# A change to a kernel

A Trainium2 kernel in raw Bass for eight cores. Each change is traced through the code before it is run; then its result is given, and at the end why.

## The inputs

From the reference program:

~~~python
D_MODEL = 2048
BATCH = 4
SEQ = 2048
DEPTH = 1
DEC_BATCH = 128
DEC_SEQ = 1
N_META = 16
D_SSD = D_MODEL
SSD_HEADDIM = 64
SSD_HEADS = D_SSD // SSD_HEADDIM
SSD_GROUPS = 4
SSD_STATE = 128
SSD_CONV = 4
D_SC = D_MODEL
SC_CONV = 3
CHUNK = 128
EPS = 1e-5
D_GN = SSD_GROUPS * SSD_STATE
D_XBC = D_SSD + 2 * D_GN
D_MIX = D_SSD + D_SC
SPLITS = (D_SSD, D_SSD + D_XBC, D_SSD + D_XBC + SSD_HEADS,
          D_SSD + D_XBC + SSD_HEADS + D_SC, D_SSD + D_XBC + SSD_HEADS + 2 * D_SC,
          D_SSD + D_XBC + SSD_HEADS + 3 * D_SC)
D_IN_PROJ = D_SSD + D_XBC + SSD_HEADS + 4 * D_SC
def setup_inputs(seed: int = 0) -> dict:
    key = jax.random.key(seed)
    ks = jax.random.split(key, 20)
    f32 = jnp.float32
    x_prompt = jax.random.normal(ks[0], (BATCH, SEQ, D_MODEL), f32)
    x_sample = jax.random.normal(ks[1], (DEC_BATCH, DEC_SEQ, D_MODEL), f32)
    state_ssm = 0.1 * jax.random.normal(ks[2], (DEPTH, DEC_BATCH, SSD_HEADS, SSD_HEADDIM, SSD_STATE), f32)
    state_ssd_conv = jax.random.normal(ks[3], (DEPTH, DEC_BATCH, SSD_CONV - 1, D_XBC), f32)
    state_short_conv = jax.random.normal(ks[4], (DEPTH, DEC_BATCH, SC_CONV - 1, D_SC), f32)
    meta_tokens = jax.random.normal(ks[5], (N_META, D_MODEL), f32)
    norm_w = 1.0 + 0.02 * jax.random.normal(ks[6], (DEPTH, D_MODEL), f32)
    w_in = jax.random.normal(ks[7], (DEPTH, D_MODEL, D_IN_PROJ), f32) * D_MODEL ** -0.5
    conv_ssd_w = jax.random.normal(ks[8], (DEPTH, SSD_CONV, D_XBC), f32) * SSD_CONV ** -0.5
    conv_ssd_b = 0.02 * jax.random.normal(ks[9], (DEPTH, D_XBC), f32)
    dt0 = jnp.exp(jax.random.uniform(ks[10], (DEPTH, SSD_HEADS), f32) * (math.log(0.1) - math.log(0.001)) + math.log(0.001))
    dt_bias = dt0 + jnp.log(-jnp.expm1(-dt0))
    a_log = jnp.log(jax.random.uniform(ks[11], (DEPTH, SSD_HEADS), f32, 1.0, 16.0))
    d_skip = 1.0 + 0.1 * jax.random.normal(ks[12], (DEPTH, SSD_HEADS), f32)
    ssd_norm_w = 1.0 + 0.02 * jax.random.normal(ks[13], (DEPTH, D_SSD), f32)
    conv_sc_w = jax.random.normal(ks[14], (DEPTH, SC_CONV, D_SC), f32) * SC_CONV ** -0.5
    sc_norm_w = 1.0 + 0.02 * jax.random.normal(ks[15], (DEPTH, D_SC), f32)
    w_out = jax.random.normal(ks[16], (DEPTH, D_MIX, D_MODEL), f32) * D_MIX ** -0.5
    final_norm_w = 1.0 + 0.02 * jax.random.normal(ks[17], (D_MODEL,), f32)
    return {"x_prompt": x_prompt, "x_sample": x_sample, "state_ssm": state_ssm,
            "state_ssd_conv": state_ssd_conv, "state_short_conv": state_short_conv,
            "meta_tokens": meta_tokens, "norm_w": norm_w, "w_in": w_in, "conv_ssd_w": conv_ssd_w,
            "conv_ssd_b": conv_ssd_b, "dt_bias": dt_bias, "a_log": a_log, "d_skip": d_skip,
            "ssd_norm_w": ssd_norm_w, "conv_sc_w": conv_sc_w, "sc_norm_w": sc_norm_w,
            "w_out": w_out, "final_norm_w": final_norm_w}
~~~

## The kernel

This version passes the check below. Parts that the changes do not touch are left out, as marked.

~~~python
import numpy as np
from contextlib import ExitStack
import concourse.bass as bass
import concourse.mybir as mybir
from concourse.bass_utils import run_bass_kernel_spmd
F32 = mybir.dt.float32
BF16 = mybir.dt.bfloat16
AF = mybir.ActivationFunctionType
ALU = mybir.AluOpType
AX = mybir.AxisListType
D = 2048
NE = 1056
HALO0, OWN0 = 16, 32
# ... lines 14 to 17 left out
HALVES = [(32, 544), (544, 1056)]
# ... lines 19 to 23 left out
        self.value, self.after = 0, {}
# ... lines 25 to 27 left out
        self.after[key] = self.value
# ... lines 29 to 32 left out
        self.after[key] = self.value
        return self.handle, 16
    def at(self, *key):
        return self.handle, (self.known[self.name][key] if self.known else 1)
# ... lines 37 to 52 left out
        for (c0, c1) in spans:
# ... lines 54 to 60 left out
def build(known=None):
# ... lines 62 to 88 left out
    JOBS, BLOCKS, OF_JOB, BANK_BEFORE, SLOT, SLOT_BEFORE = jobs_and_blocks()
    JP, JX, JZ, JS = 0, 20, 44, 60
# ... lines 91 to 93 left out
    with ExitStack() as es:
        E = es.enter_context
        def sig(name):
            s = Sig(E(nc.semaphore(name)), name, known)
            sigs[name] = s
            return s
        def sb(name, shape, dt):
            return E(nc.sbuf_tensor("s_" + name, shape, dt))
# ... lines 102 to 107 left out
        d_scr, d_copy, d_fin = sig("d_scr"), sig("d_copy"), sig("d_fin")
        d_rows = [sig("d_rows%d" % b) for b in range(2)]
        d_wout = [sig("d_wout%d" % b) for b in range(2)]
        d_res = [sig("d_res%d" % b) for b in range(9)]
        d_y = sig("d_y")
        bar = sig("bar")
# ... lines 114 to 119 stand in the diff
        pe_buf, act_buf, dve_buf = sig("pe_buf"), sig("act_buf"), sig("dve_buf")
        pe_rows, act_rows = sig("pe_rows"), sig("act_rows")
        pe_ssd, act_ssd, dve_ssd, pool_ssd = sig("pe_ssd"), sig("act_ssd"), sig("dve_ssd"), sig("pool_ssd")
        pe_smp, act_smp, dve_smp = sig("pe_smp"), sig("act_smp"), sig("dve_smp")
        pe_sum, act_sq = sig("pe_sum"), sig("act_sq")
        act_gate, dve_gate = sig("act_gate"), sig("dve_gate")
# ... lines 126 to 136 left out
        post_t = sb("post", [128, 24, NE], BF16)
        post = [post_t[:, ct, :] for ct in range(24)]
# ... lines 139 to 142 left out
        gi = sb("gi", [128, 16896], BF16)
        gbc = gi[:, 0:4096].bitcast(F32)
        hnb = [gi[:, 12288 + 2048 * b:14336 + 2048 * b] for b in range(2)]
# ... lines 146 to 156 stand in the diff
        Sb = sb("Sb", [128, 2048], BF16)
        hnTP = post_t[:, 8:24, :]
        St = [post_t[:, 16 + 4 * k:20 + 4 * k, :].rearrange("p a b -> p (a b)").bitcast(F32)[:, 0:2048]
              .rearrange("p (j n) -> p j n", j=16) for k in range(2)]
        cm = sb("cm", [128, 512], F32)
# ... lines 162 to 171 stand in the diff
        dtb_bc, alog_bc = hvec[:, 0:32], hvec[:, 32:64]
        a_bc = sb("a_bc", [128, 32], F32)
        wdt = sb("wdt", [128, 16, 32], BF16)
        dtP = sb("dtP", [128, 8, 32], F32)
        dtaP = sb("dtaP", [128, 8, 32], F32)
        dtO, dtaO = dtP, dtaP
# ... lines 178 to 185 stand in the diff
        svraw = sb("svraw", [128, 16, 16, 3], F32)
        svacc = sb("svacc", [128, 48], F32)
        tsb = sb("tsb", [128, 16, 16], F32)
        xlastP = sb("xlastP", [128, 24, 3], F32)
# ... lines 190 to 196 stand in the diff
        rs16 = sb("rs16", [128, 2, 16], F32)
        smp_f = sb("smp_f", [128, 2048], F32)
        xin = [gi[:, 4096 + 4096 * b:8192 + 4096 * b].bitcast(F32) for b in range(2)] + [Sf, smp_f]
        BtokP = smp_f[:].bitcast(BF16).rearrange("p (c n) -> p c n", c=8)
        xddP = [post[4 + b][:, 0:1024] for b in range(2)]
        sxp = smp_f[:, 0:384].rearrange("p (a b) -> p a b", a=24)
        decx, dtx, xdts, ysT = [smp_f[:, 384 + 256 * i:640 + 256 * i].rearrange("p (a b) -> p a b", a=16) for i in range(4)]
# ... lines 204 to 210 left out
        jrow = Sb
# ... lines 212 to 215 left out
        def bank(i):
# ... lines 217 to 226 stand in the diff
            return cvec[:, 96 + ct:97 + ct]
# ... lines 228 to 299 left out
        def dt_pe(e, batch):
            src, tok0 = (hnTP, 0) if batch == "P" else (hnT, OWN0)
# ... lines 302 to 312 left out
        def dt_dve_sum(e, batch):
            e.wait_ge(*pe_dt.at(batch))
            e.wait_ge(*dve_init.at("a"))
            for n, (R, dt, dta, sums) in enumerate(dt_places(batch)):
                w = sums.shape[1]
                e.tensor_tensor(out=dt[0:R], in0=sums, in1=dtb_bc[0:R, :].unsqueeze(1).to_broadcast([R, w, 32]), op=ALU.add).then_inc(*dve_dt("sum", batch, n))
        def dt_act(e, batch):
            places = dt_places(batch)
            for n, (R, dt, dta, sums) in enumerate(places):
                e.wait_ge(*dve_dt.at("sum", batch, n))
                e.activation(out=dt[0:R], in_=dt[0:R], func=AF.Exp).then_inc(*act_dt("exp", batch, n))
            for n, (R, dt, dta, sums) in enumerate(places):
                e.wait_ge(*act_dt.at("exp", batch, n))
                e.activation(out=dt[0:R], in_=dt[0:R], func=AF.Ln, bias=1.0).then_inc(*act_dt("ln", batch, n))
        def dt_dve(e, batch):
            for n, (R, dt, dta, sums) in enumerate(dt_places(batch)):
                w = sums.shape[1]
                e.wait_ge(*act_dt.at("ln", batch, n))
                if batch == "P":
# ... lines 332 to 344 stand in the diff
                e.wait_ge(*pe_mm.at(OF_JOB[SLOT_BEFORE[j]][-1]))
            e.dma_start(out=Wp[:, 2048 * s:2048 * (s + 1)], in_=w_cols[col_tile(col)]).then_inc(*d_w[s].dma(j))
        def proj_steps_pe(e, n):
            j, kind, c0, c1, bk = BLOCKS[n]
            s, src = SLOT[j], (hnTP if kind == "P" else hnT)
# ... lines 350 to 378 left out
        def conv_evict_act(e, j, n):
            _, kind, c0, c1, bk = BLOCKS[n]
            rb, ct = j % 2, JOBS[j][1]
# ... lines 382 to 387 left out
        def conv_tap_act(e, j):
            ct, rb = JOBS[j][1], j % 2
# ... lines 390 to 401 left out
        def conv_dve(e, j):
            ct, rb = JOBS[j][1], j % 2
# ... lines 404 to 460 left out
        def btok_act(e, j):
            e.wait_ge(*pe_pre.at("turned", j))
            e.copy(out=BtokP[:, :, 128 * j:128 * (j + 1)], in_=turned).then_inc(*act_pre("btok", j))
# ... lines 464 to 481 left out
        def first_act(e, j):
            ct = JOBS[j][1]
            e.wait_ge(*pe_pre.at("state", j))
            e.copy(out=Sf[:, 128 * ct:128 * (ct + 1)], in_=bank(5)[:, 0:128]).then_inc(*act_pre("first", j))
            if j == JX - 1:
                e.wait_ge(*act_pre.at("first", j))
                e.copy(out=Sb[:], in_=Sf[:]).then_inc(*act_pre("sb"))
        BUFS = [("x", scv[:, i, 1536 * h:1536 * (h + 1)], 12, i, h) for i in range(3) for h in range(2)]
        BUFS += [("v", ssc[:, i, :], 16, i, 0) for i in range(2)]
        def buffers_sp(e, r):
            kind, src, n, i, h = BUFS[r]
# ... lines 493 to 496 left out
            e.dma_start(out=xin[r % 2][0:16, 0:128 * n], in_=src).then_inc(*d_xin[r % 2].dma("buf", r))
# ... lines 498 to 500 left out
        def buffers_pe(e, r):
            kind, src, n, i, h = BUFS[r]
            pv = bank(7)[:, 0:16 * n].rearrange("p (j t) -> p j t", j=n)
            e.wait_ge(*d_xin[r % 2].at("buf", r))
# ... lines 505 to 511 stand in the diff
        def buffers_act(e, r):
            kind, src, n, i, h = BUFS[r]
            pv = bank(7)[:, 0:16 * n].rearrange("p (j t) -> p j t", j=n)
            e.wait_ge(*pe_buf.at(r))
            if kind == "x":
                e.copy(out=sraw[:, 12 * h:12 * (h + 1), :, i], in_=pv).then_inc(*act_buf(r))
            else:
# ... lines 519 to 661 stand in the diff
            if i < 7:
                e.wait_ge(*dve_ssd.at("add", i, 3))
                e.copy(out=Sb[:], in_=Sf[:]).then_inc(*act_ssd("sb", i))
            yield
        def ssd_mt_dve(e, i, g):
            c0 = chunk(i)[0]
            ab = g % 2
# ... lines 669 to 729 stand in the diff
            for q in range(4):
                if q >= 2:
                    e.wait_ge(*act_ssd.at("fin", q - 2))
                for j in range(4 * q, 4 * q + 4):
                    ins = e.transpose(out=bank(5 + q % 2)[:, 128 * (j % 4):128 * (j % 4 + 1)], in_=Sf[:, 128 * j:128 * (j + 1)], identity=identf)
                ins.then_inc(*pe_ssd("fin", q))
        def fin_act(e):
            for q in range(4):
                e.wait_ge(*pe_ssd.at("fin", q))
                e.copy(out=stgf[:, 512 * q:512 * (q + 1)], in_=bank(5 + q % 2)).then_inc(*act_ssd("fin", q))
# ... lines 740 to 779 stand in the diff
            k = b % 2
# ... lines 781 to 786 left out
            e.dma_start(out=Bc[k], in_=scr[b:b + 1, :].to_broadcast([128, 1024])).then_inc(*d_bc[k].dma(b))
        def bctok_sp(e):
            e.wait_ge(*act_smp.at("bc", 1))
            e.dma_start(out=scr, in_=bctok[0:16, :]).then_inc(*d_scr.dma())
            e.wait_ge(*d_scr.at())
        def smp_sp(e):
            e.wait_ge(*dve_ssd.at("add", 7, 3))
# ... lines 794 to 822 left out
        def z_copy_act(e, n):
            j, kind, c0, c1, bk = BLOCKS[n]
# ... lines 825 to 838 left out
        def zn_act(e, k):
            if 0 <= k < 32:
                half, i = k // 16, k % 16
                c0, c1 = HALVES[half]
# ... lines 843 to 849 left out
        def zn_pe(e, k):
            if 0 <= k < 32:
                half, i = k // 16, k % 16
# ... lines 853 to 856 left out
        def zn_dve(e, k):
            if k in (15, 31):
                half = k // 16
                c0, c1 = 512 * half, 512 * (half + 1)
                e.wait_ge(*pe_zn.at(k))
                e.tensor_scalar(out=rstz[:, c0:c1], in0=bank(7), scalar1=1.0 / D, scalar2=EPS, op0=ALU.mult, op1=ALU.add).then_inc(*dve_zn("mean", half))
# ... lines 863 to 865 left out
            elif 38 <= k < 54:
                i = k - 38
                e.wait_ge(*dve_zn.at("rstd"))
                e.scalar_tensor_tensor(out=post[i][:, OWN0:NE], in0=post[i][:, OWN0:NE], scalar=cvec[:, 120 + i:121 + i],
                                       in1=rstz, op0=ALU.mult, op1=ALU.mult).then_inc(*dve_zn("tile", i))
        def sc_square_act(e, f):
            for half, (c0, c1) in enumerate(HALVES):
# ... lines 873 to 885 stand in the diff
                e.activation(out=acc[1][:, c0:c1], in_=acc[1][:, c0:c1], func=AF.Sqrt).then_inc(*act_norm("root", half))
        def sc_norm_dve(e):
            e.wait_ge(*dve_gate.at("sc", OF_JOB[JS + 63][2]))
            for half, (c0, c1) in enumerate(HALVES):
                e.wait_ge(*pe_sum.at(15, half))
                e.tensor_scalar(out=acc[1][:, c0:c1], in0=bank(5 + half), scalar1=1.0 / D, scalar2=EPS, op0=ALU.mult, op1=ALU.add).then_inc(*dve_norm("mean", half))
            for half, (c0, c1) in enumerate(HALVES):
                e.wait_ge(*act_norm.at("root", half))
                e.reciprocal(out=acc[1][:, c0:c1], in_=acc[1][:, c0:c1]).then_inc(*dve_norm("rstd", half))
        def sc_norm_tile_dve(e, f):
            if f == 0:
                e.wait_ge(*dve_norm.at("rstd", 1))
            e.scalar_tensor_tensor(out=ysc[f][:, OWN0:NE], in0=ysc[f][:, OWN0:NE], scalar=cvec[:, 184 + f:185 + f],
                                   in1=acc[1][:, OWN0:NE], op0=ALU.mult, op1=ALU.mult).then_inc(*dve_norm("tile", f))
        def c_act(e, j, n):
            _, kind, c0, c1, bk = BLOCKS[n]
# ... lines 902 to 909 left out
        def h_dve(e, j, n):
            _, kind, c0, c1, bk = BLOCKS[n]
# ... lines 912 to 1113 left out
            e.tensor_tensor(out=oa, in0=oa, in1=bank(n % 6)[0:R, 0:width], op=ALU.add).then_inc(*dve_out("sum", p, ti))
# ... lines 1115 to 1147 left out
        def tensor_program(e):
# ... lines 1149 to 1160 left out
            for j in range(2, JZ):
# ... lines 1162 to 1165 left out
                if j <= JX + 1:
                    turn_pe(e, j - 2)
                if 7 <= j <= JX + 2:
                    state_pe(e, j - 3)
                if 2 <= j <= 18 and j % 2 == 0:
# ... lines 1171 to 1181 stand in the diff
                        next(gate, None)
            fin_pe(e)
            for j in range(JS, JS + 64):
                for b, n in enumerate(OF_JOB[j]):
# ... lines 1186 to 1195 left out
        def scalar_program(e):
            e.wait_ge(*d_cm.at())
            e.copy(out=identb[:], in_=identf).then_inc(*act_init("consts"))
            for t in range(8):
                hn_act(e, t)
                if t:
                    hn_act_out(e, t - 1)
# ... lines 1203 to 1212 stand in the diff
                        dt_act(e, "P")
                    conv_evict_act(e, j, OF_JOB[j][1])
# ... lines 1215 to 1218 left out
                if j == 3:
# ... lines 1220 to 1246 stand in the diff
                    z_silu_act(e, 2 * i + 1)
            fin_act(e)
            steps = smp_steps_act(e)
            for j in range(JS, JS + 64):
                kind, f = JOBS[j][0], JOBS[j][1]
                for b, n in enumerate(OF_JOB[j]):
# ... lines 1253 to 1276 left out
        def vector_program(e):
# ... lines 1278 to 1289 left out
            for j in range(JP, JZ):
# ... lines 1291 to 1296 left out
                if j == 26:
# ... lines 1298 to 1303 stand in the diff
            sconv_dve(e)
# ... lines 1305 to 1401 left out
    triL = np.triu(np.ones((128, 128), np.float32))
    triU = np.tril(np.ones((128, 128), np.float32), -1)
# ... lines 1404 to 1438 left out
        b, half = c // 2, c % 2
# ... lines 1440 to 1465 left out
        b, half = c // 2, c % 2
# ... lines 1467 to 1478 left out
~~~

## The check

Each version is built for the chip and then run in the instruction-level simulator with its race detector on. The run must end, and the outputs must be finite and agree with the reference within bounds. A version can fail by a data race, a semaphore race, a deadlock, NaN or inf, wrong values, a read of memory that it has not written, or a refusal by the build. The simulator fills memory that was never written with NaN and refuses most reads of bytes that still belong to an earlier tile.

## Change 1, to the kernel above

~~~diff
--- before.py
+++ after.py
@@ -114,6 +114,7 @@
         act_init, dve_init = sig("act_init"), sig("dve_init")
         act_hn, dve_hn, pe_tr = sig("act_hn"), sig("dve_hn"), sig("pe_tr")
         act_dt, dve_dt, pe_dt = sig("act_dt"), sig("dve_dt"), sig("pe_dt")
+        pe_sums, act_sums, dve_sums = sig("pe_sums"), sig("act_sums"), sig("dve_sums")
         pe_mm, act_ev, dve_ev = sig("pe_mm"), sig("act_ev"), sig("dve_ev")
         act_conv, dve_conv = sig("act_conv"), sig("dve_conv")
         pe_pre, act_pre, dve_pre = sig("pe_pre"), sig("act_pre"), sig("dve_pre")
@@ -146,11 +147,12 @@
         decT = [gi[:, 4160 + 1024 * b:5184 + 1024 * b].rearrange("p (r l) -> p r l", r=8) for b in range(2)]
         MT = [gi[:, 6208 + 1024 * b:7232 + 1024 * b].rearrange("p (r l) -> p r l", r=8) for b in range(2)]
         CTe = [gi[:, 512 * b:512 * (b + 1)].rearrange("p (r l) -> p r l", r=4) for b in range(4)]
-        CBm = gi[:, 9216:9728].rearrange("p (g l) -> p g l", g=4)
-        xdt = gi[:, 9728:11776]
-        xdd = gi[:, 11776:13824]
-        Btok = gi[:, 13824:14336]
-        zraw = [gi[:, 14336:16448].bitcast(F32), gi[:, 2048:4160].bitcast(F32)]
+        Eb = [gi[:, 8256 + 512 * b:8768 + 512 * b].rearrange("p (r l) -> p r l", r=4) for b in range(2)]
+        CBm = gi[:, 9280:9792].rearrange("p (g l) -> p g l", g=4)
+        xdt = gi[:, 9792:11840]
+        xdd = gi[:, 11840:13888]
+        Btok = gi[:, 13888:14400]
+        zraw = [gi[:, 14400:16512].bitcast(F32), gi[:, 2048:4160].bitcast(F32)]
         ysc_t = gi[:, 0:16896].rearrange("p (f t) -> p f t", f=16)
         ysc = [ysc_t[:, f, :] for f in range(16)]
         Sf = sb("Sf", [128, 2048], F32)
@@ -162,10 +164,9 @@
         identf, triL, triU, onesf = cm[:, 0:128], cm[:, 128:256], cm[:, 256:384], cm[:, 384:512]
         identb = sb("identb", [128, 128], BF16)
         onesb = sb("onesb", [128, 128], BF16)
-        triLb = sb("triLb", [128, 128], BF16)
-        dth_all = sb("dth_all", [128, 8, 2, 32], BF16)
-        penb = sb("penb", [128, 128], BF16)
-        negacs = sb("negacs", [128, 32], F32)
+        negacs = sb("negacs", [128, 8, 32], F32)
+        halo_f = sb("halo_f", [128, 2, 32], F32)
+        sel3 = sb("sel3", [96, 32], BF16)
         sq16 = sb("sq16", [128, 2, 16, 16], F32)
         cvec = sb("cvec", [128, 216], F32)
         hvec = sb("hvec", [128, 128], F32)
@@ -178,8 +179,6 @@
         dtH = sb("dtH", [16, 2, 32], F32)
         dtS = sb("dtS", [16, 2, 32], F32)
         sm = sb("sm", [128, 8, 32], F32)
-        eacs = sb("eacs", [128, 32], BF16)
-        eacsT = sb("eacsT", [32, 128], BF16)
         ss = sb("ss", [128, 8], F32)
         sxraw = sb("sxraw", [128, 24, 16], F32)
         sraw = gi[:, 12288:15360].bitcast(F32).rearrange("p (a b c) -> p a b c", a=24, b=16)
@@ -190,7 +189,10 @@
         xlastE = sb("xlastE", [128, 24, 3], F32)
         vlast = sb("vlast", [128, 16, 2], F32)
         szs = sb("szs", [128, 16, 16], F32)
-        sqb = [sb("sqb%d" % b, [128, 512], BF16) for b in range(2)]
+        sq_b = sb("sq_b", [128, 1024], BF16)
+        sqb = [sq_b[:, 512 * b:512 * (b + 1)] for b in range(2)]
+        acsT3 = sq_b[0:96, :].rearrange("p (c l) -> p c l", c=8)
+        cd_all = tsb[:].rearrange("p a b -> p (a b)").rearrange("p (c h) -> p c h", c=8)
         dAT = sb("dAT", [32, 2, 16], F32)
         ysn = sb("ysn", [128, 32, 16], BF16)
         junk = sb("junk", [128, 128], F32)
@@ -217,10 +219,8 @@
             return ps[:, 512 * i:512 * (i + 1)]
         def bank_bf(i):
             return ps[:, 512 * i:512 * (i + 1)].bitcast(BF16)
-        b1bf = bank_bf(1)
         xtok_ps = ps[:, 1024:2048].bitcast(BF16).rearrange("p (c t) -> p c t", c=16)
-        btok_ps = bank_bf(0)[:, 0:512].rearrange("p (g t) -> p g t", g=4)
-        sm_ps = bank(1)[:, 128:224]
+        btok_ps = bank_bf(1)[:, 0:512].rearrange("p (g t) -> p g t", g=4)
         def cw(i, ct):
             return cvec[:, 24 * i + ct:24 * i + ct + 1]
         def cb_(ct):
@@ -332,13 +332,51 @@
                     e.tensor_scalar(out=dt[0:R], in0=dt[0:R], scalar1=hvec[:, 64:65], scalar2=None, op0=ALU.mult).then_inc(*dve_dt("mask"))
                     e.wait_ge(*dve_dt.at("mask"))
                 e.tensor_tensor(out=dta[0:R], in0=dt[0:R], in1=a_bc[0:R, :].unsqueeze(1).to_broadcast([R, w, 32]), op=ALU.mult).then_inc(*dve_dt("dta", batch, n))
-            if batch == "O":
-                e.wait_ge(*dve_dt.at("dta", "O", 0))
-                e.tensor_copy(out=dth_all[:, :, 0, :], in_=dtaO[:]).then_inc(*dve_dt("high"))
-                e.wait_ge(*dve_dt.at("high"))
-                e.tensor_copy(out=sm[:], in_=dth_all[:, :, 0, :]).then_inc(*dve_dt("high32"))
-                e.wait_ge(*dve_dt.at("high32"))
-                e.tensor_tensor(out=dth_all[:, :, 1, :], in0=dtaO[:], in1=sm[:], op=ALU.subtract).then_inc(*dve_dt("low"))
+        acs3 = gi[:, 0:768].rearrange("p (c r) -> p c r", c=8)
+        acr = gi[:, 1024:1536].bitcast(F32).rearrange("p (c h) -> p c h", c=8)
+        sums7 = bank(7)[:, 0:256].rearrange("p (c h) -> p c h", c=8)
+        def sums_pe(e, part):
+            flat = dtaO[:].rearrange("p c h -> p (c h)")
+            if part == 0:
+                e.wait_ge(*dve_dt.at("dta", "O", 2))
+                e.matmul(bank(7)[:, 0:256], lhsT=triU, rhs=flat, start=True, stop=True)
+                e.matmul(bank(7)[:, 256:512], lhsT=onesf, rhs=flat, start=True, stop=True).then_inc(*pe_sums(part))
+            elif part == 1:
+                e.wait_ge(*act_sums.at("total"))
+                e.matmul(bank(7)[:, 0:256], lhsT=triL, rhs=flat, start=True, stop=True)
+                e.matmul(bank(7)[0:16, 256:288], lhsT=triU[0:16, 0:16], rhs=dtH[:, 1, :], start=True, stop=True)
+                e.matmul(bank(7)[:, 288:320], lhsT=onesf[0:16, :], rhs=dtH[:, 1, :], start=True, stop=True).then_inc(*pe_sums(part))
+            else:
+                e.wait_ge(*dve_sums.at("low"))
+                e.wait_ge(*act_sums.at("htotal"))
+                for c in range(8):
+                    ins = e.transpose(out=bank_bf(7)[0:96, 128 * c:128 * (c + 1)], in_=acs3[:, c, :], identity=identb[:])
+                ins.then_inc(*pe_sums(part))
+        def sums_act(e, part):
+            e.wait_ge(*pe_sums.at(part))
+            if part == 0:
+                e.activation(out=sm[:], in_=sums7, func=AF.Exp).then_inc(*act_sums("end"))
+                e.activation(out=cd_all, in_=bank(7)[:, 256:512].rearrange("p (c h) -> p c h", c=8), func=AF.Exp).then_inc(*act_sums("total"))
+            elif part == 1:
+                e.activation(out=negacs[:], in_=sums7, func=AF.Copy, scale=-1.0).then_inc(*act_sums("negacs"))
+                e.activation(out=halo_f[0:16, 0, :], in_=bank(7)[0:16, 256:288], func=AF.Exp).then_inc(*act_sums("hend"))
+                e.activation(out=halo_f[:, 1, :], in_=bank(7)[:, 288:320], func=AF.Exp).then_inc(*act_sums("htotal"))
+            else:
+                e.copy(out=acsT3, in_=bank_bf(7)[0:96, :].rearrange("p (c l) -> p c l", c=8)).then_inc(*act_sums("acsT3"))
+        def sums_dve(e, part):
+            if part == 0:
+                e.wait_ge(*act_sums.at("end"))
+                e.tensor_tensor(out=sm[:], in0=sm[:], in1=dtO[:], op=ALU.mult).then_inc(*dve_sums("w2"))
+            else:
+                e.wait_ge(*act_sums.at("htotal"))
+                e.tensor_tensor(out=halo_f[0:16, 0, :], in0=halo_f[0:16, 0, :], in1=dtH[:, 0, :], op=ALU.mult).then_inc(*dve_sums("hw2"))
+                e.tensor_scalar(out=acr, in0=negacs[:], scalar1=-1.0, scalar2=None, op0=ALU.mult).then_inc(*dve_sums("acs"))
+                for k, name in enumerate(("high", "mid", "low")):
+                    e.wait_ge(*dve_sums.at("acs" if k == 0 else "rest%d" % k))
+                    e.tensor_copy(out=acs3[:, :, 32 * k:32 * k + 32], in_=acr).then_inc(*dve_sums(name))
+                    if k < 2:
+                        e.wait_ge(*dve_sums.at(name))
+                        e.tensor_tensor(out=acr, in0=acr, in1=acs3[:, :, 32 * k:32 * k + 32], op=ALU.subtract).then_inc(*dve_sums("rest%d" % (k + 1)))
         def w_pool(e, j):
             s, col = SLOT[j], JOBS[j][2]
             if SLOT_BEFORE[j] is not None:
@@ -505,7 +543,7 @@
             if r >= 1:
                 e.wait_ge(*act_buf.at(r - 1))
             else:
-                e.wait_ge(*dve_dt.at("sum", "O", 2))
+                e.wait_ge(*act_sums.at("acsT3"))
             for j in range(n):
                 ins = e.transpose(out=pv[:, j, :], in_=xin[r % 2][0:16, 128 * j:128 * (j + 1)], identity=identf[0:16, 0:16])
             ins.then_inc(*pe_buf(r))
@@ -519,143 +557,111 @@
                 e.copy(out=svraw[:, :, :, i], in_=pv).then_inc(*act_buf(r))
         def chunk(i):
             if i < 0:
-                return HALO0, 16, dtH[:, 0, :], dtH[:, 1, :]
-            return OWN0 + 128 * i, 128, dtO[:, i, :], dtaO[:, i, :]
-        def quarter(g, hh):
-            qq = 2 * g + hh
-            return qq % 4, (0 if qq % 2 == 0 else 2), (1 if qq % 2 == 0 else 3)
+                return HALO0, 16, dtH[:, 0, :], halo_f[0:16, 0, :], halo_f[:, 1, :]
+            return OWN0 + 128 * i, 128, dtO[:, i, :], sm[:, i, :], cd_all[:, i, :]
+        STATE_BANK = (0, 1, 4, 5)
         def ssd_seg_pe(e, i, g):
-            dth = dth_all[:, i, :, :]
-            for r in range(8):
-                h = 8 * g + r
-                outp = bank(4 + r // 4)[:, 128 * (r % 4):128 * (r % 4 + 1)]
-                if r % 4 == 0:
-                    if g == 0 and i >= 0:
-                        e.wait_ge(*dve_ssd.at("add", i - 1, 3))
-                    if g >= 1:
-                        e.wait_ge(*act_ssd.at("dec", i, g - 1, r // 4))
-                for hl in range(2):
-                    e.matmul(outp, lhsT=dth[:, hl, h:h + 1].to_broadcast([128, 128]), rhs=triLb[:], start=(hl == 0), stop=False)
-                ins = e.matmul(outp, lhsT=identb[:], rhs=penb[:], start=False, stop=True)
-                if r % 4 == 3:
-                    ins.then_inc(*pe_ssd("seg", i, g, r // 4))
-        def ssd_cte_pe(e, i, g):
-            for hh in range(2):
-                cbi, eb, yb = quarter(g, hh)
-                if (g, hh) == (0, 0):
-                    e.wait_ge(*act_ssd.at("btok", i))
-                if (g, hh) == (0, 1):
-                    e.wait_ge(*dve_ssd.at("xdt", i))
-                if g >= 1:
-                    e.wait_ge(*dve_ssd.at("cte", i, g - 1, hh))
-                for r4 in range(4):
-                    h = 8 * g + 4 * hh + r4
-                    ins = e.matmul(bank(eb)[:, 128 * r4:128 * (r4 + 1)], lhsT=identb[0:32, h:h + 1].to_broadcast([32, 128]),
-                                   rhs=eacsT[:], start=True, stop=True)
-                ins.then_inc(*pe_ssd("e", i, g, hh))
+            for half in range(2):
+                if g == 0 and i == 0:
+                    e.wait_ge(*act_sums.at("acsT3"))
+                if g == 0:
+                    e.wait_ge(*dve_ssd.at("add", i - 1, 2 + half))
+                else:
+                    e.wait_ge(*act_ssd.at("dec", i, g - 1, half))
+                for r in range(4):
+                    h = 8 * g + 4 * half + r
+                    ins = e.matmul(bank(4 + half)[:, 128 * r:128 * (r + 1)], lhsT=sel3[:, h:h + 1].to_broadcast([96, 128]),
+                                   rhs=acsT3[:, i, :], start=True, stop=True)
+                ins.then_inc(*pe_ssd("seg", i, g, half))
         def ssd_y_pe(e, i, g):
             ab = g % 2
             e.wait_ge(*dve_ssd.at("mt", i, g))
             for hh in range(2):
-                cbi, eb, yb = quarter(g, hh)
+                q = 2 * g + hh
                 e.wait_ge(*dve_ssd.at("cte", i, g, hh))
                 if g >= 1:
                     e.wait_ge(*dve_ssd.at("y", i, g - 1, hh))
+                elif hh == 0:
+                    e.wait_ge(*dve_ssd.at("cbm", i))
+                else:
+                    e.wait_ge(*act_ssd.at("btok", i))
                 for t2 in range(2):
                     tt = 2 * hh + t2
-                    yps = bank(yb)[:, 128 * t2:128 * (t2 + 1)]
+                    yps = bank(hh)[:, 128 * t2:128 * (t2 + 1)]
                     for hp in range(2):
                         r = 2 * tt + hp
                         h = 8 * g + r
                         e.matmul(yps[64 * hp:64 * hp + 64, :], lhsT=xdt[:, 64 * h:64 * h + 64], rhs=MT[ab][:, r, :], start=True, stop=False)
-                        ins = e.matmul(yps[64 * hp:64 * hp + 64, :], lhsT=Sb[:, 64 * h:64 * h + 64], rhs=CTe[cbi][:, r - 4 * hh, :], start=False, stop=True)
+                        ins = e.matmul(yps[64 * hp:64 * hp + 64, :], lhsT=Sb[:, 64 * h:64 * h + 64], rhs=CTe[q % 4][:, r - 4 * hh, :], start=False, stop=True)
                 ins.then_inc(*pe_ssd("y", i, g, hh))
+        def ssd_xtok_pe(e, i):
+            c0, L = chunk(i)[0:2]
+            if i >= 0:
+                e.wait_ge(*dve_ssd.at("xdd" if i == 0 else "xdt", i - 1))
+            for ct in range(16):
+                ins = e.transpose(out=xtok_ps[0:L, ct, :], in_=post[ct][:, c0:c0 + L], identity=identb[:])
+            ins.then_inc(*pe_ssd("xtok", i))
         def ssd_pe(e, i):
-            c0, L, dt_ap, dta_ap = chunk(i)
+            c0, L = chunk(i)[0:2]
             with_y = i >= 0
-            if i >= 0:
-                e.wait_ge(*dve_ssd.at("add", i - 1, 3))
-                e.wait_ge(*act_ssd.at("btok", i - 1))
-            e.matmul(sm_ps[0:L, 0:32], lhsT=triU[0:L, 0:L], rhs=dta_ap, start=True, stop=True)
-            ins = e.matmul(sm_ps[:, 32:64], lhsT=onesf[0:L, :], rhs=dta_ap, start=True, stop=True)
-            if with_y:
-                ins = e.matmul(sm_ps[0:L, 64:96], lhsT=triL[0:L, 0:L], rhs=dta_ap, start=True, stop=True)
-            ins.then_inc(*pe_ssd("sums", i))
-            if with_y:
+            if i < 0:
+                ssd_xtok_pe(e, i)
+            else:
+                e.wait_ge(*dve_ssd.at("add", i - 1, 0))
                 for g in range(4):
                     ins = e.matmul(bank(0)[:, 128 * g:128 * (g + 1)], lhsT=post[16 + g][:, c0:c0 + 128],
                                    rhs=post[20 + g][:, c0:c0 + 128], start=True, stop=True)
                 ins.then_inc(*pe_ssd("cb", i))
-            for ct in range(16):
-                ins = e.transpose(out=xtok_ps[0:L, ct, :], in_=post[ct][:, c0:c0 + L], identity=identb[:])
-            ins.then_inc(*pe_ssd("xtok", i))
-            yield 4
-            if with_y:
-                e.wait_ge(*act_ssd.at("negacs", i))
-                e.transpose(out=b1bf[0:32, 0:128], in_=eacs[:], identity=identb[:]).then_inc(*pe_ssd("eacst", i))
-                e.wait_ge(*dve_ssd.at("cbm", i))
+                e.wait_ge(*dve_ssd.at("add", i - 1, 1))
             for g in range(4):
                 ins = e.transpose(out=btok_ps[0:L, g, :], in_=post[16 + g][:, c0:c0 + L], identity=identb[:])
             ins.then_inc(*pe_ssd("btok", i))
-            yield 0
+            yield 4
             if with_y:
                 ssd_seg_pe(e, i, 0)
                 ssd_seg_pe(e, i, 1)
                 yield 4
-                e.wait_ge(*act_ssd.at("eacst", i))
-                ssd_cte_pe(e, i, 0)
+                ssd_y_pe(e, i, 0)
                 ssd_seg_pe(e, i, 2)
                 yield 4
-                ssd_cte_pe(e, i, 1)
-                ssd_y_pe(e, i, 0)
-                yield 4
+                ssd_y_pe(e, i, 1)
                 ssd_seg_pe(e, i, 3)
-                ssd_cte_pe(e, i, 2)
-                yield 0
-                ssd_y_pe(e, i, 1)
-                ssd_cte_pe(e, i, 3)
                 yield 4
                 ssd_y_pe(e, i, 2)
                 ssd_y_pe(e, i, 3)
-                yield 0
-                e.wait_ge(*dve_ssd.at("y", i, 3, 1))
+                yield 4
             e.wait_ge(*act_ssd.at("btok", i))
+            if i < 7:
+                ssd_xtok_pe(e, i + 1)
             e.wait_ge(*dve_ssd.at("xdd", i))
             for g in range(4):
-                e.matmul(bank(2 + g), lhsT=Btok[0:L, 128 * g:128 * (g + 1)], rhs=xdd[0:L, 512 * g:512 * (g + 1)],
+                if with_y and g < 2:
+                    e.wait_ge(*dve_ssd.at("y", i, 3, g))
+                if with_y and g >= 2:
+                    e.wait_ge(*act_ssd.at("dec", i, 3, g - 2))
+                e.matmul(bank(STATE_BANK[g]), lhsT=Btok[0:L, 128 * g:128 * (g + 1)], rhs=xdd[0:L, 512 * g:512 * (g + 1)],
                          start=True, stop=True).then_inc(*pe_ssd("state", i, g))
             yield 4
         def ssd_dec_act(e, i, g):
             ab = g % 2
-            for r in range(8):
-                h = 8 * g + r
-                if r % 4 == 0:
-                    e.wait_ge(*pe_ssd.at("seg", i, g, r // 4))
-                    if r == 0 and g >= 2:
-                        e.wait_ge(*dve_ssd.at("mt", i, g - 2))
-                ins = e.activation(out=decT[ab][:, r, :], in_=bank(4 + r // 4)[:, 128 * (r % 4):128 * (r % 4 + 1)],
-                                   func=AF.Exp, bias=negacs[:, h:h + 1])
-                if r % 4 == 3:
-                    ins.then_inc(*act_ssd("dec", i, g, r // 4))
+            for half in range(2):
+                e.wait_ge(*pe_ssd.at("seg", i, g, half))
+                if g >= 1:
+                    e.wait_ge(*dve_ssd.at("cte", i, g - 1, half))
+                e.activation(out=Eb[half], in_=bank(4 + half).rearrange("p (r l) -> p r l", r=4), func=AF.Exp).then_inc(*act_ssd("e", i, g, half))
+                if g >= 2 and half == 0:
+                    e.wait_ge(*dve_ssd.at("mt", i, g - 2))
+                for r in range(4):
+                    h = 8 * g + 4 * half + r
+                    ins = e.activation(out=decT[ab][:, 4 * half + r, :], in_=bank(4 + half)[:, 128 * r:128 * (r + 1)],
+                                       func=AF.Exp, bias=negacs[:, i, h:h + 1])
+                ins.then_inc(*act_ssd("dec", i, g, half))
         def ssd_act(e, i):
-            c0, L, dt_ap, dta_ap = chunk(i)
-            with_y = i >= 0
-            dend, cd = sm[0:L, 1, :], sm[:, 2, :]
-            e.wait_ge(*pe_ssd.at("sums", i))
-            if i >= 0:
-                e.wait_ge(*dve_ssd.at("w2", i - 1))
-                e.wait_ge(*pool_ssd.at(i - 1))
-            e.activation(out=dend, in_=sm_ps[0:L, 0:32], func=AF.Exp).then_inc(*act_ssd("dend", i))
-            e.activation(out=cd, in_=sm_ps[:, 32:64], func=AF.Exp).then_inc(*act_ssd("cd", i))
-            if with_y:
-                e.activation(out=eacs[:], in_=sm_ps[:, 64:96], func=AF.Exp).then_inc(*act_ssd("eacs", i))
-                e.activation(out=negacs[:], in_=sm_ps[:, 64:96], func=AF.Copy, scale=-1.0).then_inc(*act_ssd("negacs", i))
-                e.wait_ge(*pe_ssd.at("eacst", i))
-                e.copy(out=eacsT[:], in_=b1bf[0:32, 0:128]).then_inc(*act_ssd("eacst", i))
+            L = chunk(i)[1]
             e.wait_ge(*pe_ssd.at("btok", i))
             e.copy(out=Btok[0:L, :], in_=btok_ps[0:L].rearrange("p g t -> p (g t)")).then_inc(*act_ssd("btok", i))
-            if with_y:
-                e.wait_ge(*act_ssd.at("negacs", i))
+            yield
+            if i >= 0:
                 for g in range(4):
                     ssd_dec_act(e, i, g)
                     yield
@@ -669,61 +675,64 @@
             e.wait_ge(*act_ssd.at("dec", i, g, 1))
             if g >= 2:
                 e.wait_ge(*pe_ssd.at("y", i, g - 2, 1))
-            e.tensor_tensor(out=MT[ab], in0=decT[ab], in1=CBm[:, g, :].unsqueeze(1).to_broadcast([128, 8, 128]), op=ALU.mult).then_inc(*dve_ssd("mt", i, g))
+            e.scalar_tensor_tensor(out=MT[ab], in0=decT[ab], scalar=1.0, in1=CBm[:, g, :].unsqueeze(1).to_broadcast([128, 8, 128]),
+                                   op0=ALU.min, op1=ALU.mult).then_inc(*dve_ssd("mt", i, g))
+        def ssd_cte_dve(e, i, g):
+            c0 = chunk(i)[0]
             for hh in range(2):
-                cbi, eb, yb = quarter(g, hh)
-                e.wait_ge(*pe_ssd.at("e", i, g, hh))
-                e.tensor_tensor(out=CTe[cbi], in0=bank(eb).rearrange("p (r l) -> p r l", r=4),
-                                in1=post[20 + g][:, c0:c0 + 128].unsqueeze(1).to_broadcast([128, 4, 128]), op=ALU.mult).then_inc(*dve_ssd("cte", i, g, hh))
+                e.wait_ge(*act_ssd.at("e", i, g, hh))
+                if g >= 2:
+                    e.wait_ge(*pe_ssd.at("y", i, g - 2, hh))
+                e.tensor_tensor(out=CTe[(2 * g + hh) % 4], in0=Eb[hh], in1=post[20 + g][:, c0:c0 + 128].unsqueeze(1).to_broadcast([128, 4, 128]),
+                                op=ALU.mult).then_inc(*dve_ssd("cte", i, g, hh))
         def ssd_y_dve(e, i, g):
             c0 = chunk(i)[0]
             for hh in range(2):
-                cbi, eb, yb = quarter(g, hh)
                 e.wait_ge(*pe_ssd.at("y", i, g, hh))
                 for t2 in range(2):
                     ct = 4 * g + 2 * hh + t2
-                    yps = bank(yb)[:, 128 * t2:128 * (t2 + 1)]
+                    yps = bank(hh)[:, 128 * t2:128 * (t2 + 1)]
                     ins = e.scalar_tensor_tensor(out=post[ct][:, c0:c0 + 128], in0=post[ct][:, c0:c0 + 128], scalar=cvec[:, 200 + ct:201 + ct],
                                                  in1=yps, op0=ALU.mult, op1=ALU.add)
                 ins.then_inc(*dve_ssd("y", i, g, hh))
         def ssd_dve(e, i):
-            c0, L, dt_ap, dta_ap = chunk(i)
+            c0, L, dt_ap, w2 = chunk(i)[0:4]
             with_y = i >= 0
-            dend, w2 = sm[0:L, 1, :], sm[0:L, 3, :]
             xt3 = xtok_ps[0:L].rearrange("p c t -> p (c t)").rearrange("p (h q) -> p h q", h=32)
+            e.wait_ge(*pe_ssd.at("xtok", i))
+            e.tensor_tensor(out=xdd[0:L, :].rearrange("p (h q) -> p h q", h=32), in0=xt3,
+                            in1=w2.unsqueeze(2).to_broadcast([L, 32, 64]), op=ALU.mult).then_inc(*dve_ssd("xdd", i))
             if with_y:
                 e.wait_ge(*pe_ssd.at("cb", i))
                 e.tensor_tensor(out=CBm, in0=bank(0).rearrange("p (g l) -> p g l", g=4),
                                 in1=triL.unsqueeze(1).to_broadcast([128, 4, 128]), op=ALU.mult).then_inc(*dve_ssd("cbm", i))
-            e.wait_ge(*act_ssd.at("dend", i))
-            e.tensor_tensor(out=w2, in0=dt_ap, in1=dend, op=ALU.mult).then_inc(*dve_ssd("w2", i))
-            e.wait_ge(*pe_ssd.at("xtok", i))
-            e.wait_ge(*dve_ssd.at("w2", i))
-            e.tensor_tensor(out=xdd[0:L, :].rearrange("p (h q) -> p h q", h=32), in0=xt3,
-                            in1=w2.unsqueeze(2).to_broadcast([L, 32, 64]), op=ALU.mult).then_inc(*dve_ssd("xdd", i))
-            if with_y:
                 e.tensor_tensor(out=xdt[0:L, :].rearrange("p (h q) -> p h q", h=32), in0=xt3,
                                 in1=dt_ap.unsqueeze(2).to_broadcast([L, 32, 64]), op=ALU.mult).then_inc(*dve_ssd("xdt", i))
-                e.wait_ge(*act_ssd.at("eacst", i))
+                e.wait_ge(*dve_ssd.at("xdt", i))
+                ssd_cte_dve(e, i, 0)
                 ssd_mt_dve(e, i, 0)
+                ssd_cte_dve(e, i, 1)
                 ssd_mt_dve(e, i, 1)
                 ssd_y_dve(e, i, 0)
+                ssd_cte_dve(e, i, 2)
                 ssd_mt_dve(e, i, 2)
                 ssd_y_dve(e, i, 1)
+                ssd_cte_dve(e, i, 3)
                 ssd_mt_dve(e, i, 3)
                 ssd_y_dve(e, i, 2)
                 ssd_y_dve(e, i, 3)
-            sb0 = 2
             e.wait_ge(*pool_ssd.at(i))
             for g in range(4):
                 e.wait_ge(*pe_ssd.at("state", i, g))
-                e.tensor_tensor(out=Sf[:, 512 * g:512 * (g + 1)], in0=Sf[:, 512 * g:512 * (g + 1)], in1=bank(sb0 + g), op=ALU.add).then_inc(*dve_ssd("add", i, g))
+                e.tensor_tensor(out=Sf[:, 512 * g:512 * (g + 1)], in0=Sf[:, 512 * g:512 * (g + 1)], in1=bank(STATE_BANK[g]), op=ALU.add).then_inc(*dve_ssd("add", i, g))
         def ssd_pool(e, i):
-            e.wait_ge(*act_ssd.at("cd", i))
             if i >= 0:
                 e.wait_ge(*act_ssd.at("sb", i - 1))
+            else:
+                e.wait_ge(*act_pre.at("sb"))
+                e.wait_ge(*act_sums.at("htotal"))
             e.tensor_tensor(out=Sf[:].rearrange("p (h q) -> p h q", h=32), in0=Sf[:].rearrange("p (h q) -> p h q", h=32),
-                            in1=sm[:, 2, :].unsqueeze(2).to_broadcast([128, 32, 64]), op=ALU.mult).then_inc(*pool_ssd(i))
+                            in1=chunk(i)[4].unsqueeze(2).to_broadcast([128, 32, 64]), op=ALU.mult).then_inc(*pool_ssd(i))
         def fin_pe(e):
             e.wait_ge(*dve_ssd.at("add", 7, 3))
             e.wait_ge(*act_ev.at(OF_JOB[JS][0] - 1))
@@ -740,40 +749,44 @@
         def fin_sp(e):
             e.wait_ge(*act_ssd.at("fin", 3))
             e.dma_start(out=ssm_fin.rearrange("(j p) n -> p j n", p=128), in_=stgf.rearrange("p (j n) -> p j n", j=16)).then_inc(*d_fin.dma())
-        def smp_prep_pe(e):
-            e.wait_ge(*act_smp.at("da"))
-            for q in range(2):
-                src = dtS[:, 1, :] if q == 0 else dtS[:, 0, :]
-                ins = e.transpose(out=bank(4)[0:32, 16 * q:16 * (q + 1)], in_=src, identity=identf[0:16, 0:16])
-            ins.then_inc(*pe_smp("dat"))
+        def spread_pe(e, part):
+            if part == 0:
+                e.wait_ge(*act_smp.at("da"))
+                e.wait_ge(*act_buf.at(len(BUFS) - 1))
+                for q in range(2):
+                    ins = e.transpose(out=bank(7)[0:32, 16 * q:16 * (q + 1)], in_=dtS[:, 1 - q, :], identity=identf[0:16, 0:16])
+                ins.then_inc(*pe_smp("dat"))
+                return
             e.wait_ge(*act_smp.at("dat"))
             for q in range(2):
-                pv = bank(4 + q)[:, 0:256].rearrange("p (j b) -> p j b", j=16)
+                pv = bank(7)[:, 256 * q:256 * q + 256].rearrange("p (j b) -> p j b", j=16)
                 for j in range(16):
                     for hp in range(2):
                         h = 2 * j + hp
                         ins = e.matmul(pv[64 * hp:64 * hp + 64, j, :], lhsT=identf[0:32, h:h + 1].to_broadcast([32, 64]),
                                        rhs=dAT[:, q, :], start=True, stop=True)
-                ins.then_inc(*pe_smp("spread", q))
+            ins.then_inc(*pe_smp("spread"))
+        def spread_act(e, part):
+            if part == 0:
+                e.wait_ge(*pe_smp.at("dat"))
+                e.copy(out=dAT[:].rearrange("h q b -> h (q b)"), in_=bank(7)[0:32, 0:32]).then_inc(*act_smp("dat"))
+                return
+            e.wait_ge(*pe_smp.at("spread"))
+            for q in range(2):
+                e.copy(out=(decx if q == 0 else dtx), in_=bank(7)[:, 256 * q:256 * q + 256].rearrange("p (j b) -> p j b", j=16)).then_inc(*act_smp("spread", q))
+        def bc_pe(e):
             for q in range(8):
-                if q % 4 == 0:
-                    e.wait_ge(*act_smp.at("spread", q // 4))
                 ins = e.transpose(out=bank(4 + q // 4)[0:16, 128 * (q % 4):128 * (q % 4 + 1)], in_=sxp[:, 16 + q, :], identity=identf)
                 if q % 4 == 3:
                     ins.then_inc(*pe_smp("bc", q // 4))
             e.wait_ge(*act_smp.at("bc", 1))
-        def smp_prep_act(e):
-            e.activation(out=dtS[:, 1, :], in_=dtS[:, 1, :], func=AF.Exp).then_inc(*act_smp("da"))
-            e.wait_ge(*pe_smp.at("dat"))
-            e.copy(out=dAT[:].rearrange("h q b -> h (q b)"), in_=bank(4)[0:32, 0:32]).then_inc(*act_smp("dat"))
-            for q in range(2):
-                e.wait_ge(*pe_smp.at("spread", q))
-                e.copy(out=(decx if q == 0 else dtx), in_=bank(4 + q)[:, 0:256].rearrange("p (j b) -> p j b", j=16)).then_inc(*act_smp("spread", q))
+        def bc_act(e):
             for q in range(2):
                 e.wait_ge(*pe_smp.at("bc", q))
                 e.copy(out=bctok[0:16, 512 * q:512 * (q + 1)], in_=bank(4 + q)[0:16, :]).then_inc(*act_smp("bc", q))
         def smp_prep_dve(e):
             e.wait_ge(*act_smp.at("spread", 1))
+            e.wait_ge(*act_conv.at("ssilu"))
             e.tensor_tensor(out=xdts, in0=sxp[:, 0:16, :], in1=dtx, op=ALU.mult).then_inc(*dve_smp("xdt"))
             e.memset(ysT.rearrange("p a b -> p (a b)"), 0.0).then_inc(*dve_smp("clear"))
         def smp_load_sp(e, b):
@@ -873,13 +886,13 @@
                 e.wait_ge(*dve_gate.at("sc", OF_JOB[JS + 4 * f + 3][2]))
                 if f >= 1:
                     e.wait_ge(*pe_sum.at(f - 1, half))
-                e.activation(out=sqb[half][:], in_=ysc[f][:, c0:c1], func=AF.Square).then_inc(*act_sq(f, half))
+                e.activation(out=sqb[half], in_=ysc[f][:, c0:c1], func=AF.Square).then_inc(*act_sq(f, half))
         def sc_sum_pe(e, f):
             for half in range(2):
                 e.wait_ge(*act_sq.at(f, half))
                 if f == 0:
                     e.wait_ge(*act_ssd.at("fin", 3))
-                e.matmul(bank(5 + half), lhsT=onesb[:], rhs=sqb[half][:], start=(f == 0), stop=(f == 15)).then_inc(*pe_sum(f, half))
+                e.matmul(bank(5 + half), lhsT=onesb[:], rhs=sqb[half], start=(f == 0), stop=(f == 15)).then_inc(*pe_sum(f, half))
         def sc_norm_act(e):
             for half, (c0, c1) in enumerate(HALVES):
                 e.wait_ge(*dve_norm.at("mean", half))
@@ -1171,11 +1184,15 @@
                     hn_pe(e, 8 + (j - 2) // 2)
                 if j == 25:
                     dt_pe(e, "O")
-                if 29 <= j < 37:
-                    buffers_pe(e, j - 29)
+                if j in (28, 30, 32):
+                    sums_pe(e, (j - 28) // 2)
+                if 33 <= j < 41:
+                    buffers_pe(e, j - 33)
+                if j >= 41 and j < 43:
+                    spread_pe(e, j - 41)
             barrier(e, 0, "pe")
             gate = z_steps_pe(e)
-            smp_prep_pe(e)
+            bc_pe(e)
             for i in range(-1, 8):
                 for room in ssd_pe(e, i):
                     for _ in range(room if i >= 0 else 0):
@@ -1203,10 +1220,20 @@
             hn_act_out(e, 7)
             e.wait_ge(*d_const.at(1))
             e.copy(out=onesb[:], in_=onesf)
-            e.copy(out=triLb[:], in_=triL)
-            e.activation(out=penb[:], in_=triU, func=AF.Copy, scale=-30000.0)
+            for k in range(3):
+                e.copy(out=sel3[32 * k:32 * k + 32, :], in_=identf[32 * k:32 * k + 32, 32 * k:32 * k + 32])
             e.activation(out=a_bc[:], in_=alog_bc, func=AF.Exp).then_inc(*act_init("a"))
             for j in range(JP, JZ):
+                if 3 <= j <= 6:
+                    btok_act(e, j - 3)
+                if 8 <= j <= JX + 3:
+                    first_act(e, j - 4)
+                if j in (29, 31, 33):
+                    sums_act(e, (j - 29) // 2)
+                if 34 <= j < 42:
+                    buffers_act(e, j - 34)
+                if 42 <= j < 44:
+                    spread_act(e, j - 42)
                 if j < 2:
                     conv_evict_act(e, j, OF_JOB[j][0])
                     if j == 0:
@@ -1220,27 +1247,24 @@
                     decay_act(e)
                 if j >= 1:
                     conv_silu_act(e, j - 1)
-                if 3 <= j <= 6:
-                    btok_act(e, j - 3)
-                if 8 <= j <= JX + 3:
-                    first_act(e, j - 4)
                 if 1 <= j <= 17 and j % 2:
                     hn_act(e, 8 + (j - 1) // 2)
                 if 3 <= j <= 19 and j % 2:
                     hn_act_out(e, 8 + (j - 3) // 2)
                 if j == 26:
                     dt_act(e, "O")
-                if 30 <= j < 38:
-                    buffers_act(e, j - 30)
+                if j == 29:
+                    e.wait_ge(*dve_dt.at("dta", "O", 1))
+                    e.activation(out=dtS[:, 1, :], in_=dtS[:, 1, :], func=AF.Exp).then_inc(*act_smp("da"))
             conv_silu_act(e, JZ - 1)
             sconv_act(e)
             barrier(e, 0, "act")
-            smp_prep_act(e)
+            bc_act(e)
             gate = iter(range(OF_JOB[JZ][0], OF_JOB[JS][0]))
             for i in range(-1, 8):
                 for part, _ in enumerate(ssd_act(e, i)):
                     if i >= 0:
-                        for _ in range((0, 1, 1, 3, 1)[part]):
+                        for _ in range((1, 0, 1, 1, 2, 1)[part]):
                             z_copy_act(e, next(gate))
                 if i >= 0:
                     z_silu_act(e, 2 * i)
@@ -1298,6 +1322,10 @@
                     dt_dve_sum(e, "O")
                 if j == 27:
                     dt_dve(e, "O")
+                if j == 30:
+                    sums_dve(e, 0)
+                if j == 31:
+                    sums_dve(e, 1)
                 conv_dve(e, j)
                 if 1 <= j <= 17 and j % 2:
                     hn_dve(e, 8 + (j - 1) // 2)
~~~

### Trace

1. The diff by hunk.
 - Signals: `pe_sums`, `act_sums`, `dve_sums` are added.
 - `gi` map: `Eb` at 8256:9280; `CBm`, `xdt`, `xdd`, `Btok`, `zraw[0]` move up by 64.
 - Tensors: `triLb`, `dth_all`, `penb`, `eacs`, `eacsT` go. `negacs` becomes [128,8,32]; `halo_f` and `sel3` are new; `sqb` becomes two slices of `sq_b`. `acsT3` aliases `sq_b` and `cd_all` aliases `tsb`.
 - PSUM views: `btok_ps` moves from bank 0 to bank 1; `sm_ps` and `b1bf` go.
 - `sums_*`: all cumulative sums are made once, in bank 7.
 - `buffers_pe`: waits on `act_sums` "acsT3".
 - SSD: seg uses `sel3`, e comes from ACT, states use banks 0, 1, 4, 5, xtok runs one chunk ahead.
 - Sample prep: spread moves to bank 7 inside the j loop; `bc_*` stays after the barrier.
 - Programs: slots of j and z-copy counts change.

2. Space. Removed per partition: 256+1024+256+128+64+256 = 1984 bytes. Added: 1024+256+64 = 1344. `sq_b` is 2048 bytes, as the two tiles were. The total falls. In `gi`: xdt 9792+2048=11840, xdd to 13888, Btok to 14400, zraw[0] to 16512, below 16896. None overlap. `sraw` (12288:15360) is used before the barrier; whether DVE takes it too is not printed.

3. Sums, part 0. PE at j=28 waits `dve_dt.at("dta", "O", 2)`, issued by DVE at j=27. Bank 7 columns 0:256 and 256:512 hold single start/stop groups on disjoint columns, so the `has_written` clearing the Trainium skill's PSUM page describes harms nothing. `triU` is `np.tril(..., -1)`, so output m sums k>m: the decay to chunk end. ACT at j=29 writes `sm` and `cd_all`; DVE at j=30 multiplies `sm` by `dtO` after "end".

4. Parts 1 and 2. PE at j=30 waits "total", which follows "end" on ACT's FIFO, so both bank 7 reads are done. `triL` is `np.triu`, an inclusive sum. ACT at j=31 writes `negacs`, `halo_f`. DVE at j=31 waits "htotal", writes `acr`, then high, mid, low with a wait between each copy and the in-place subtract. PE at j=32 waits "low" and "htotal"; eight transposes fill [96, 1024] bf16, exactly 2 KiB. ACT copies them at j=33. `sel3` is three stacked 32-identities, so K=96 sums the three pieces into an fp32 value.
 `acs3` (gi 0:768) and `acr` (gi 1024:1536) lie over `gbc`; hn work ends at j=19 and dt "O" at j=25 consumes it.

5. Is `dtS` exponentiated before its dta exists? The j=29 code waits only `dve_dt.at("dta", "O", 1)`, and the order of `dt_places` is not printed. But `sums_act(0)` stands at the top of the same iteration and waits `pe_sums`, which waited dta "O" 2. Either order is covered.

6. Circular waits in the j loop. ACT 29 needs PE 28; PE 30 needs ACT 29; ACT 31 needs PE 30; PE 32 needs DVE 31, which needs ACT 31; ACT 33 needs PE 32. Buffers: PE 33..40, ACT 34..41. Spread: PE 41 needs act_buf(7) at the top of ACT 41, which needs PE 40. PE 42 needs ACT 42, which needs PE 41. ACT 43 closes it. `btok_act(j-3)` at ACT's top needs `turn_pe` of PE j-1; `first_act(j-4)` needs `state_pe(j-4)`, also PE j-1. Every edge points backwards; the DVE producers for `state_pe` are in left-out lines.

7. Spread. Both halves share bank 7, disjoint columns, after "dat" was read out. `decx`, `dtx` lie at smp_f 384:896, long after `BtokP` was used. `smp_prep_dve` gains the "ssilu" wait, replacing the order that the old prep after the barrier gave `sxp`. That key is raised in a left-out line.

8. SSD chunk -1. xtok(-1) in banks 2,3; btok(-1) in bank 1; PE waits act btok, then xtok(0) waits xdd(-1), the only DVE reader. States go to bank 0, bank 1 (btok read), and 4, 5 (bc read, awaited through `act_smp.at("bc", 1)`). Pool(-1) waits act_pre "sb" and "htotal", so `Sf` has been copied and `halo_f` written.

9. SSD chunk 0.
 - cb waits add(-1,0), btok waits add(-1,1), seg halves wait add(-1,2) and add(-1,3): the four state banks in order.
 - y hh=0 writes bank 0 after "cbm"; y hh=1 writes bank 1 after act "btok"; later groups wait dve y(g-1,hh).
 - Does y read `Sb` before ACT copied it? mt(0,0) waits dec(0,0,1), which follows "sb" -1 on ACT.
 - `Eb[half]`: ACT waits cte(g-1,half). `CTe`: slot (2g+hh)%4 waits pe y(g-2,hh). `MT` and `decT` keep their g-2 waits.
 - States: bank 0 waits y(3,0), bank 1 y(3,1), bank 4 dec(3,0), bank 5 dec(3,1).
 - xtok(1) is issued before state(0). Could DVE overwrite `xdd` while state(0) reads it? DVE's four adds wait each "state" before `ssd_dve(1)` begins, so it cannot.
 - `Btok` for chunk 1 waits pe btok(1), after state(0) on PE.

10. Middle and last chunks. At g=0 of chunk 4, `decT` and `Eb` are free because ACT waited add(3,3), behind every mt and cte on DVE. Chunk 7 skips xtok and "sb"; `fin_pe` waits add(7,3).

11. Progress of z. PE rooms per chunk are 4×6=24, formerly also 24. ACT copies are 1+0+1+1+2+1 = 6, formerly 6. Taking four steps per block, ACT's second copy after dec(3) needs the block behind y2, y3, which need only dec(3): no circle.

12. Upper triangle. The −30000 mask is gone, so for l<s the exponent is positive. With dt near 0.15 and a near 16, a 128-step sum may reach about 300, and exp gives inf in `decT`. Does inf reach a product with 0? `op0=ALU.min` with 1.0 makes it 1 before the `CBm` multiply, whose entries there are 0 through `triL`. Legal entries are at most about 1. Outputs stay finite; the stated check concerns outputs.

13. Aliases. `cd_all` lives in `tsb` from j=29 to Pool(7). The users of `tsb` are left out; its shape suits the short-conv sample path, which runs in the JS jobs. `acsT3` is last read by seg(7,3); `sqb` in sc_square is written in the JS phase. `sm` has no printed writer after j=30, and w2 reaches xdd on DVE through PE's "low" wait.

14. Forecast. No printed line leaves a read unordered, a circle or an illegal operand. The riskiest new access is `decT` holding inf, closed by `op0=ALU.min`; next is `cd_all` over `tsb`, which left-out lines decide. A pass is expected.

Verdict before the run: it passes the check (chance of passing: 68 in 100).

### Result

The version produced NaN or inf.

~~~text
NonfiniteError: dt.float32@ps_set+2304:[[4096, 128], [1, 128]]_acted has 787 nonfinite elements, 4.803466796875%
~~~

## Trying a fix

The message names a `ps` view at +2304. Rows of `ps` are 4096 fp32, and 2304 = 4·512 + 256, so this is bank 4, r = 2, 128 columns: the input of a `decT` activation in `ssd_dec_act`. Of its 128·128 results 787, or 4.80 %, are nonfinite. `seg` now holds the cumulative sum at l, and `bias=negacs` takes away that at s. For l < s the difference is positive, and fp32 Exp overflows above about 88. The change removed the `penb` matmul that kept it very negative. Step 12 foresaw inf, but `op0=ALU.min` comes after the activation, whose own result is refused. The exponent must be bounded before Exp. Restoring the mask in `seg` would spoil `Eb`, which reads every column, so the clamp has to follow "e".

~~~diff
--- before.py
+++ after.py
@@ -652,9 +652,7 @@
                 if g >= 2 and half == 0:
                     e.wait_ge(*dve_ssd.at("mt", i, g - 2))
-                for r in range(4):
-                    h = 8 * g + 4 * half + r
-                    ins = e.activation(out=decT[ab][:, 4 * half + r, :], in_=bank(4 + half)[:, 128 * r:128 * (r + 1)],
-                                       func=AF.Exp, bias=negacs[:, i, h:h + 1])
-                ins.then_inc(*act_ssd("dec", i, g, half))
+                e.wait_ge(*dve_ssd.at("clamp", i, g, half))
+                e.activation(out=decT[ab][:, 4 * half:4 * half + 4, :], in_=bank(4 + half).rearrange("p (r l) -> p r l", r=4),
+                             func=AF.Exp).then_inc(*act_ssd("dec", i, g, half))
         def ssd_act(e, i):
             L = chunk(i)[1]
@@ -682,4 +680,9 @@
             for hh in range(2):
                 e.wait_ge(*act_ssd.at("e", i, g, hh))
+                for r in range(4):
+                    h = 8 * g + 4 * hh + r
+                    seg = bank(4 + hh)[:, 128 * r:128 * (r + 1)]
+                    ins = e.tensor_scalar(out=seg, in0=seg, scalar1=negacs[:, i, h:h + 1], scalar2=0.0, op0=ALU.add, op1=ALU.min)
+                ins.then_inc(*dve_ssd("clamp", i, g, hh))
                 if g >= 2:
                     e.wait_ge(*pe_ssd.at("y", i, g - 2, hh))
~~~

DVE adds `negacs` and takes the minimum with 0 in fp32 PSUM after "e", so Exp yields at most 1 and legal entries keep their values. ACT waits "clamp"; PE rewrites the bank only after "dec". DVE reaches each clamp behind mt(g-1) and y(g-2), both already behind the PE work that produced this seg, so no circle appears. No space is added. The main risk is a fault the early stop hid, such as `cd_all` over `tsb`. Chance of passing: 77 in 100.

The patched version passed the check.

The run confirms that with the exponent held at or below 0 no other fault shows in this check; nothing was run on a chip. The patch cures the overflow. It gives up `decT` following `Eb` on ACT without a DVE round trip, and leaves `op0=ALU.min` idle. Two claims need correction. "has to follow" holds for a clamp in place only. "both already behind the PE work" fails for mt(g-1) at half 0: mt(g-1) waits dec(g-1,1), while seg(g,0) waited only dec(g-1,0). There is still no circle, because dec(g-1,1) needs clamp(g-1,1), which stands before mt(g-1) on DVE.

## Why change 1 failed

The rule that decides comes from the message: a nonfinite result of the activation itself stops the run, whatever a later instruction makes of it. The original kernel's per-head `rhs=penb[:]` matmul protected this same activation by putting about −30000 into the masked exponents, so that exp gave 0.

On a chip likely only the checker objects (not run): inf would be clamped to 1, then multiplied by `CBm`'s zero.

The trace in hindsight. Step 12 went wrong. It had the removed mask and "exp gives inf in `decT`", then closed the suspicion with "Outputs stay finite; the stated check concerns outputs." That assumed without checking that intermediates are not examined. The check's own list of failures says "NaN or inf" without limiting it to outputs.

The order of instructions also showed it: the `scalar_tensor_tensor` with `op0=ALU.min` runs only after "dec" is raised, so its clamp protects `MT`, not `decT`. Step 14 repeats the error by calling the inf "closed by `op0=ALU.min`". The patched version takes the minimum before Exp instead.

The counts of steps 2 and 11 hold: 1984 bytes removed, 1344 added, 24 z steps and 6 copies per chunk.

To carry over. When a change drops an additive mask before an exp and clamps afterwards, bound the exponent over the masked elements too: under a check that rejects inf on the way, the activation's own result must be finite.
